# A change to a kernel

A Trainium2 kernel in Tile. Each change is traced through the code before it is run; then its result is given, and at the end why.

## The inputs

From the reference program:

~~~python
D_MODEL = 1024
BATCH = 1
SEQ = 512
DEPTH = 1
DEC_BATCH = 8
DEC_SEQ = 4
PAST_LEN = 4096
PAGE_SIZE = 128
H_A = 4
DK = 256
DV = 512
RET_CHUNK = 128
ROPE_BASE = 10000.0
GM_WIDTH = 1024
GM_GROUPS = 8
GM_GC = GM_WIDTH // GM_GROUPS
GM_CHUNK = 128
D_FF = 4 * D_MODEL
PLE_DIM = 256
EPS = 1e-6
Q_W = H_A * DK
V_W = H_A * DV
IN_SPLITS = (Q_W, Q_W, V_W, V_W, GM_WIDTH, GM_WIDTH, D_MODEL, D_MODEL)
IN_W = sum(IN_SPLITS)
kernel_name = "retnet_gmlp_gated_hybrid_step"
_drawn_inputs = setup_inputs
def setup_inputs(seed: int = 0) -> dict:
    key = jax.random.key(seed)
    ks = jax.random.split(key, 24)
    f = jnp.float32
    def nrm(k, shape, scale):
        return jax.random.normal(k, shape, f) * scale
    def gain(k, shape):
        return 1.0 + 0.05 * jax.random.normal(k, shape, f)
    return {
        "x_prompt": nrm(ks[0], (BATCH, SEQ, D_MODEL), 1.0),
        "x_sample": nrm(ks[1], (DEC_BATCH, DEC_SEQ, D_MODEL), 1.0),
        "p_prompt": nrm(ks[2], (DEPTH, BATCH, SEQ, PLE_DIM), 1.0),
        "p_sample": nrm(ks[3], (DEPTH, DEC_BATCH, DEC_SEQ, PLE_DIM), 1.0),
        "state_ret": nrm(ks[4], (DEPTH, DEC_BATCH, H_A, DK, DV), 0.1),
        "g_mix": gain(ks[5], (DEPTH, D_MODEL)),
        "w_in": nrm(ks[6], (DEPTH, D_MODEL, IN_W), D_MODEL ** -0.5),
        "g_ret": gain(ks[7], (DEPTH, V_W)),
        "w_s": nrm(ks[8], (DEPTH, GM_GROUPS, GM_CHUNK, GM_CHUNK), 0.5 * GM_CHUNK ** -0.5),
        "b_s": 1.0 + 0.01 * jax.random.normal(ks[9], (DEPTH, GM_GROUPS, GM_CHUNK), f),
        "g_gm": gain(ks[10], (DEPTH, GM_WIDTH)),
        "w_br_a": nrm(ks[11], (DEPTH, V_W, D_MODEL), V_W ** -0.5),
        "w_br_b": nrm(ks[12], (DEPTH, GM_WIDTH, D_MODEL), GM_WIDTH ** -0.5),
        "w_o": nrm(ks[13], (DEPTH, D_MODEL, D_MODEL), D_MODEL ** -0.5),
        "g_mlp": gain(ks[14], (DEPTH, D_MODEL)),
        "w_up": nrm(ks[15], (DEPTH, D_MODEL, D_FF), D_MODEL ** -0.5),
        "w_down": nrm(ks[16], (DEPTH, D_FF, D_MODEL), D_FF ** -0.5),
        "g_ple": gain(ks[17], (DEPTH, D_MODEL)),
        "w_pg": nrm(ks[18], (DEPTH, D_MODEL, D_MODEL), D_MODEL ** -0.5),
        "w_pp": nrm(ks[19], (DEPTH, PLE_DIM, D_MODEL), PLE_DIM ** -0.5),
        "g_final": gain(ks[20], (D_MODEL,)),
    }
def setup_inputs(seed=0):
    import zlib
    import numpy as np
    out = dict(_drawn_inputs(seed))
    spreads = {}
    factors = {}
    for name, (base, spread) in spreads.items():
        noise = np.random.default_rng([zlib.crc32(name.encode()), seed]).standard_normal(out[name].shape)
        drawn = base * np.exp(spread * noise) if base else spread * noise
        out[name] = __import__('jax').numpy.asarray(drawn.astype(out[name].dtype))
    for name, factor in factors.items():
        out[name] = (out[name] * factor).astype(out[name].dtype)
    return out
~~~

## The kernel

This version passes the check below. Parts that the changes do not touch are left out, as marked.

~~~python
from collections import deque
from contextlib import ExitStack
import concourse.bass as bass
import concourse.tile as tile
from concourse import mybir
from concourse.masks import make_identity
F32 = mybir.dt.float32
F32R = mybir.dt.float32r
AF = mybir.ActivationFunctionType
ALU = mybir.AluOpType
PSUM = bass.MemoryType.PSUM
P = 128
D = 1024
KD = D // P
LP = 512
NB = 8
LS = 4
NS = NB * LS
T = LP + NS
TH = T // 2
H = 4
DK = 256
DV = 512
PAST = 4096
EPS = 1e-6
GROUPS = 8
SLAB = 1024
N_SLOTS = 62
MORE = (7, 5)
ROOM1 = (4, 3, 0, 3)
ROOM2 = (1, 1, 1, 6)
# ... lines 32 to 38 stand in the diff
VALUES = (1, 2)
AHEAD = (2, 3, 4, 6, 8, 10, 11, 12)
STATE = (4, 5, 6, 8, 10, 12, 13, 14)
PROMPT_STATE = (2, 4)
PROMPT_OUTPUT = (9, 11, 16, 17)
END = (18, 19, 20, 22)
LAST = KD - 4
CHUNKS = ((0, 1), (1, 2), (3, 2), (5, 2), (7, 1))
G_MIX, G_MLP, G_PLE, G_FINAL, G_RET, G_GM = 0, 8, 16, 24, 32, 48
N_G = 56
class Slots:
# ... lines 50 to 52 left out
    def grow(self, pool, n):
        for _ in range(n):
            self.free.append(len(self.pools))
            self.pools.append(pool)
    def get(self, dtype=F32):
        i = self.free.popleft()
        self.count += 1
        t = self.pools[i].tile([P, T], dtype, tag=f"s{i}", name=f"s{i}_{self.count}")
        self.where[id(t)] = (i, t)
        return t
    def put(self, *tiles):
        for t in tiles:
            i, _ = self.where.pop(id(t))
            self.free.append(i)
def halves(ap):
    return ap.rearrange("p (a b) -> p a b", a=2)
def layer(tc, a, o):
    nc = tc.nc
    act, dve, pool, pe = nc.scalar, nc.vector, nc.gpsimd, nc.tensor
    with ExitStack() as ctx:
        enter = ctx.enter_context
        cp = enter(tc.tile_pool(name="const", bufs=1))
        wp = enter(tc.tile_pool(name="weights", bufs=4))
        sp = enter(tc.tile_pool(name="slots", bufs=1))
        head_pools = ExitStack()
        hp = head_pools.enter_context(tc.tile_pool(name="heads", bufs=1))
        psd = [head_pools.enter_context(tc.tile_pool(name="psd", bufs=2, space=PSUM))]
        psm = [head_pools.enter_context(tc.tile_pool(name="psm", bufs=4, space=PSUM))]
        slots = Slots(sp, N_SLOTS)
        get, put = slots.get, slots.put
        pending = []
        def later(n, fn):
            pending.append([n, fn])
        def chores(plan):
            for n, fn, *args in sorted(plan, key=lambda p: p[0]):
                later(n, lambda fn=fn, args=args: fn(*args))
        def tick():
# ... lines 90 to 93 left out
            for _, fn in due:
                fn()
        def split(hi, lo, src):
            act.copy(hi, src)
            dve.tensor_tensor(out=lo, in0=src, in1=hi.bitcast(F32), op=ALU.subtract)
        class Feed:
            def __init__(self):
                self.jobs, self.loaded, self.parts, self.steps = deque(), deque(), deque(), deque()
                self.raws, self.hls, self.busy, self.sums = [], [], 0, None
                self.limit = {"wide": 0, "small": 0, "slots": 2}
            def room(self, pool_, raws, hls, smalls, ahead):
                self.raws = [(pool_, raws)] * raws + self.raws
                self.hls = [(pool_, hls)] * hls + self.hls
                self.limit["wide"] += hls
                self.limit["small"] += smalls
                self.ahead, self.small_pool = ahead, pool_
                self.raw_turn, self.hl_turn = deque(self.raws), deque(self.hls)
            def plan(self, kind, *srcs):
                self.jobs.append((kind, srcs))
            def raw(self):
                pool_, n = self.raw_turn[0]
# ... lines 115 to 121 stand in the diff
                    if self.busy >= len(self.raws) or (fast and not self.limit["small"]):
                        return
                    if fast and self.sums is None:
                        self.sums = self.load_sums(*srcs)
                        continue
                    self.jobs.popleft()
                    if fast:
# ... lines 129 to 140 stand in the diff
                nc.sync.dma_start(t[:, 512:], s1[:, :512])
                pool.dma_start(t, s1, accum_op=ALU.add)
                return t
            def load_pair(self, s0, s1):
                v, t = self.raw(), self.sums
                self.sums = None
                w = self.small_pool.tile([P, 512], F32, tag="raw2", name="raw2", bufs=2)
                nc.sync.dma_start(v, s0)
                nc.sync.dma_start(w, s1[:, 512:])
                return v, t, w
            def wide(self, src, pieces=1):
                pool_, n = self.hl_turn[0]
                self.hl_turn.rotate(-1)
                t = pool_.tile([P, 2 * SLAB], F32R, tag="hl", name="hl", bufs=n)
                for i in range(pieces):
                    c, d = (slice(i * SLAB // pieces + e, (i + 1) * SLAB // pieces + e) for e in (0, SLAB))
                    split(t[:, c], t[:, d], src[:, c])
                return [(t[:, :SLAB], t[:, SLAB:])]
            def small(self, src):
                t = self.small_pool.tile([P, SLAB], F32R, tag="hl2", name="hl2", bufs=self.limit["small"])
                split(t[:, :512], t[:, 512:], src)
                return [(t[:, :512], t[:, 512:])]
            def stay(self, src):
                part = []
                for i in range(2):
                    hi, lo = get(F32R), get(F32R)
                    split(hi[:, :512], lo[:, :512], src[:, i * 512 : (i + 1) * 512])
                    part.append((hi, lo))
                return part
            def expand(self, kind, tiles):
                def done(part, n):
                    self.busy -= n
                    return part
                if kind == "fast":
                    v, t, w = tiles
                    def sums():
                        part = self.wide(t)
                        dve.tensor_tensor(out=t[:, 512:], in0=t[:, 512:], in1=v[:, :512], op=ALU.add)
                        dve.tensor_tensor(out=t[:, :512], in0=t[:, 512:], in1=v[:, 512:], op=ALU.add)
                        return part
                    return [
                        ("wide", lambda: self.wide(v)),
                        ("wide", sums),
                        ("small", lambda: self.small(w)),
                        ("wide", lambda: done(self.wide(t), 2)),
# ... lines 186 to 192 stand in the diff
                        if not self.loaded:
                            self.load()
                        if not self.loaded:
                            return
                        self.steps.extend(self.expand(*self.loaded.popleft()))
                    what, fn = self.steps[0]
                    if sum(p[0] == what for p in self.parts) + held.get(what, 0) >= self.limit[what]:
                        return
                    self.steps.popleft()
                    self.parts.append((what, fn()))
            def take(self, **held):
                self.fill(self.ahead, **held)
                self.load()
                return self.parts.popleft()[1]
        feed = Feed()
        feed.room(wp, *ROOM1)
        def at(w, e):
            n = SLAB // len(w)
# ... lines 211 to 220 left out
        def dense(ps, parts, some=(0, 1), first=True, last=True):
            n = len(parts)
            for i, (wh, wl, xh, xl) in enumerate(parts):
                if i % 2 == 0:
                    tick()
                for j, (w, x) in enumerate(((wh, xh), (wh, xl), (wl, xh))):
                    for s in some:
                        pe.matmul(
# ... lines 229 to 231 left out
                            start=first and i == 0 and j == 0,
# ... lines 233 to 235 left out
        def tile_of(xs):
            w = feed.take()
            ps = Product()
            dense(ps, [(*at(w, k * P), *xs[k]) for k in range(KD)])
            return ps
        lo_half, hi_half = slice(0, TH), slice(TH, T)
        def operand_steps(x0, x1, plain=None):
            res, held, temps = {}, [], []
            def sums():
# ... lines 245 to 247 left out
                dve.scalar_tensor_tensor(
                    out=ta[:, hi_half], in0=ta[:, lo_half], scalar=-1.0, in1=x1[:, hi_half],
                    op0=ALU.mult, op1=ALU.subtract,
                )
            def more_sums():
                ta, tb = temps
                dve.tensor_tensor(out=tb[:, lo_half], in0=x1[:, hi_half], in1=x0[:, hi_half], op=ALU.subtract)
                dve.scalar_tensor_tensor(
                    out=tb[:, hi_half], in0=ta[:, hi_half], scalar=-1.0, in1=x1[:, lo_half],
                    op0=ALU.mult, op1=ALU.subtract,
                )
            def blocks():
                if plain is None:
                    b0, h1, l1 = get(F32R), get(F32R), get(F32R)
                    split(b0[:, lo_half], b0[:, hi_half], x0[:, lo_half])
                    split(h1, l1, x1)
                    held.extend((b0, h1, l1))
                    res["B00"] = b0[:, lo_half], b0[:, hi_half]
                else:
                    (h0, l0), (h1, l1) = plain
# ... lines 268 to 287 left out
        def fast_run(pairs):
            def go(ps, w, c, ops, name, first=False):
                tick()
                for k in range(4):
                    (wh, wl), (xh, xl) = at(w, c * 512 + k * P), ops[k][0][name]
                    for j, (a_, b_) in enumerate(((wh, xh), (wh, xl), (wl, xh))):
                        pe.matmul(ps, a_, b_, start=first and k == j == 0, stop=k == 3 and j == 2,
                                  skip_group_check=True)
            def begin(ops, **held):
                pa, w0 = bank("fa")[:, :TH], feed.take(**held)
                go(pa, w0, 0, ops, "B00", True)
                return pa, w0
            now = begin(pairs[0][0])
            for i, (ops, to) in enumerate(pairs):
                add = isinstance(to, tuple)
                pa, w0 = now
                t0, t1, out = get(), get(), Product()
                pb, pc = out.p
                act.copy(t0[:, lo_half], pa)
                w1 = feed.take(wide=1)
                go(pc, w1, 1, ops, "T1", True)
                if add:
                    x0, x1 = to
                    dve.tensor_tensor(out=x1[:, hi_half], in0=x1[:, hi_half], in1=pc, op=ALU.subtract)
                w3, w2 = feed.take(wide=2), feed.take(wide=2, small=1)
                go(pa, w2, 1, ops, "T2")
                act.copy(t0[:, hi_half], pa)
                if add:
                    dve.tensor_tensor(out=x0, in0=x0, in1=t0, op=ALU.add)
                go(pb, w0, 1, ops, "B10", True)
                go(pa, w1, 0, ops, "T3")
                act.activation(t1[:, hi_half], pa, AF.Copy, scale=-1.0)
                if not add:
                    dve.tensor_tensor(out=t1[:, hi_half], in0=t1[:, hi_half], in1=pc, op=ALU.subtract)
                    act.activation(t1[:, hi_half], t1[:, hi_half], to)
                if i + 1 < len(pairs):
                    now = begin(pairs[i + 1][0], wide=1, small=1)
                go(pa, [w3[0], w3[0]], 0, ops, "T4")
                if add:
                    act.activation(t1[:, lo_half], pa, AF.Copy, scale=-1.0)
                    dve.tensor_tensor(out=x1, in0=x1, in1=t1, op=ALU.add)
                else:
                    act.activation(t1[:, lo_half], pa, to, scale=-1.0)
                go(pc, w2, 0, ops, "B11")
                if add:
                    dve.tensor_tensor(out=halves(x0), in0=halves(x0), in1=out.all, op=ALU.add)
                    put(t0, t1)
                    yield to
                else:
                    dve.tensor_tensor(out=halves(t0), in0=halves(t0), in1=out.all, op=ALU.add)
                    act.activation(t0, t0, to)
                    yield t0, t1
        def first_two(xs, turns):
            w, ps = [feed.take(), feed.take(wide=1)], [Product(), Product()]
            for ks in turns:
                for i in range(2):
                    dense(ps[i], [(*at(w[i], k * P), *xs[k]) for k in ks], first=ks[0] == 0, last=ks[-1] == KD - 1)
            return ps
        def tiles_from(xs):
            yield from first_two(xs, (range(KD - 2), range(KD - 2, KD)))
            for _ in range(2, KD):
                yield tile_of(xs)
        def operand(t):
            hi, lo = get(F32R), get(F32R)
            split(hi, lo, t)
            put(t)
            return hi, lo
        def bank3(ps, pairs, rows=P):
            n = len(pairs)
# ... lines 357 to 369 stand in the diff
            both = two_banks("norm") if len(psd) > 1 and not single else None
            for j, (c0, c1) in enumerate(cols):
                ps = (both[:, j] if both is not None else bank("norm"))[:, : c1 - c0]
                for i, t in enumerate(totals):
                    pe.matmul(ps, ones, t[:, c0 - at0 : c1 - at0], start=i == 0, stop=i == len(totals) - 1)
                mean.append(ps)
            for (c0, c1), ps in zip(cols, mean):
                act.activation(r[:, c0:c1], ps, AF.Sqrt, bias=eps, scale=1.0 / n)
            c = slice(cols[0][0], cols[-1][1])
            dve.reciprocal(r[:, c], r[:, c])
            return r
        def scaled_split(src, g):
            hi, lo = get(F32R), get(F32R)
            act.activation(hi, src, AF.Copy, scale=g)
            dve.scalar_tensor_tensor(
                out=lo, in0=src, scalar=g, in1=hi.bitcast(F32), op0=ALU.mult, op1=ALU.subtract
            )
            return hi, lo
        def plan_branch_a(h):
            for m2 in range(4):
# ... lines 390 to 402 stand in the diff
            for k in range(8):
                feed.plan("plain", a[n][k])
        for n in ("w_up", "w_down"):
            for k in range(8):
                feed.plan("plain", a[n][k])
        def plan_up(f, ks):
            for k in ks:
                feed.plan("fast", a["w_up"][8 * f + k], a["w_up"][8 * f + k + 4])
        def plan_down(f):
            for k in range(0, 8, 2):
                feed.plan("fast", a["w_down"][8 * f + k], a["w_down"][8 * f + k + 1])
# ... lines 414 to 418 left out
        feed.plan("plain", a["w_pp"][0])
        plan_down(3)
        feed.plan("plain", a["w_pp"][1])
        for i in range(KD):
            feed.plan("stay" if i <= LAST else "plain", a["w_pg"][i])
        eps = cp.tile([P, 1], F32, tag="eps", name="eps")
        dve.memset(eps, EPS)
        gcols = cp.tile([P, N_G], F32, tag="gcols", name="gcols")
        nc.sync.dma_start(gcols, a["gcols"])
        ones = cp.tile([P, P], F32, tag="ones", name="ones")
        dve.memset(ones, 1.0)
        ps = bank("warm")
        for _ in range(WARM):
            pe.matmul(ps[:, :P], ones, ones, start=True, stop=True)
        warm = cp.tile([P, 1], F32, tag="warm", name="warm")
# ... lines 434 to 451 stand in the diff
        st_dec = cp.tile([P, H, 4], F32, tag="st_dec", name="st_dec")
        sts = cp.tile([96, H], F32, tag="sts", name="sts")
        maskb = cp.tile([96, NB], F32, tag="maskb", name="maskb")
        dsam = cp.tile([96, H, NS], F32, tag="dsam", name="dsam")
        fold = cp.tile([64, NS], F32, tag="fold", name="fold")
        for t, n in ((st_dec, "st_dec"), (sts, "sts"), (maskb, "maskb"), (dsam, "dsam"), (fold, "fold")):
            nc.sync.dma_start(t, a[n])
        ident = cp.tile([P, P], F32, tag="ident", name="ident")
# ... lines 460 to 468 stand in the diff
            return tile_of(xs)
        def times_r1(ps):
            t = get()
            dve.tensor_tensor(out=halves(t), in0=ps.all, in1=halves(r1s["r"]), op=ALU.mult)
            return t
        def copied(ps):
            t = get()
            act.copy(halves(t), ps.all)
            return t
        def halved(t):
            hi, lo = get(F32R), get(F32R)
            split(hi, lo, t)
            return t, hi, lo
        def pair():
            return [copied(next_in()) for _ in range(2)]
        new_xs = []
        def normalise(k):
            t = xs_raw[k]
            dve.scalar_tensor_tensor(out=t, in0=t, scalar=g(G_MIX, k), in1=r1s["r"], op0=ALU.mult, op1=ALU.mult)
            new_xs.append(operand(t))
# ... lines 489 to 492 left out
        def rotary(o1, o2, r=None):
            if r is not None:
                for t in (o1, o2):
                    dve.tensor_tensor(out=t, in0=t, in1=r, op=ALU.mult)
            b, d = get(), get()
            dve.tensor_tensor(out=d, in0=o1, in1=sin, op=ALU.mult)
            dve.tensor_tensor(out=o1, in0=o1, in1=cos, op=ALU.mult)
            dve.tensor_tensor(out=b, in0=o2, in1=sin, op=ALU.mult)
            dve.tensor_tensor(out=o2, in0=o2, in1=cos, op=ALU.mult)
            dve.tensor_tensor(out=o1, in0=o1, in1=b, op=ALU.subtract)
            dve.tensor_tensor(out=o2, in0=o2, in1=d, op=ALU.add)
            put(b, d)
        acc_a = [None] * KD
        def branch_a(h, ya):
            for m2 in range(4):
                w = feed.take()
                for i in range(2):
                    m = 2 * m2 + i
                    ps = Product()
                    dense(ps, [(*at(w, k * 256 + i * P), *ya[k]) for k in range(4)])
                    if h == 0:
                        acc_a[m] = get()
                    if h == 0:
                        act.copy(halves(acc_a[m]), ps.all)
                    else:
                        dve.tensor_tensor(out=halves(acc_a[m]), in0=halves(acc_a[m]), in1=ps.all, op=ALU.add)
            for y in ya:
                put(*y)
        class Head:
            pass
        def head_tables(c):
# ... lines 524 to 526 left out
            c.qmask = hp.tile([P, NB * NS], F32, tag="qmask", name="qmask")
            q.dma_start(c.qmask, a["qmask"][c.h])
        def queries(c, o1, o2):
            c.qs = hp.tile([P, 2, NS], F32, tag="qs", name="qs")
            c.q, c.qhl = [], []
            for i, t in enumerate((o1, o2)):
                pool.tensor_copy(c.qs[:, i], t[:, LP:])
                hi, lo = get(F32R), get(F32R)
                split(hi, lo, t)
                put(t)
                c.q.append((hi, lo))
            for i in range(2):
                f, hl = get(), get(F32R)
                f3 = f[:, :256].rearrange("p (b s) -> p b s", b=NB)
                hl3 = hl[:, :512].rearrange("p (b s) -> p b s", b=NB)
                dve.tensor_tensor(
                    out=f3,
                    in0=c.qs[:, i, None, :].to_broadcast([P, NB, NS]),
# ... lines 545 to 649 left out
        def state_ahead(c, b):
            km = hp.tile([96, DK], F32R, tag="km", name="km", bufs=2)
            act.activation(km, c.k3.bitcast(F32), AF.Copy, scale=maskb[:, b : b + 1])
            raw = hp.tile([P, 2, DV], F32, tag="state", name="state", bufs=STATES)
            nc.sync.dma_start(raw, a["state"][b, c.h].rearrange("(i p) v -> p i v", i=2))
            parts = []
# ... lines 656 to 660 left out
        def sample_state(c, b):
# ... lines 662 to 665 left out
            km, raw, parts = c.states.pop(b)
# ... lines 667 to 742 left out
        def gates(c):
            c.gate = []
            for m2 in range(2):
                for i in range(2):
                    ps, t = next_in(), get()
                    act.activation(halves(t), ps.all, AF.Sigmoid)
                    dve.scalar_tensor_tensor(
                        out=halves(t), in0=ps.all, scalar=g(G_RET, 4 * c.h + 2 * m2 + i), in1=halves(t),
                        op0=ALU.mult, op1=ALU.mult,
                    )
                    c.gate.append(t)
        before = None
        for h in range(H):
# ... lines 756 to 759 left out
            if h == 0:
                q = [copied(ps) for ps in first_two(xs, [(k,) for k in range(KD)])]
                start_norm()
                r = r1s["r"]
                chores([(2 * j, normalise, j) for j in range(KD)])
                k = [times_r1(next_in()) for _ in range(2)]
# ... lines 766 to 769 left out
            plan = [(n[0], rotary, *k), (n[1], keys, c, *k), (n[2], rotary, *q, r), (n[3], queries, c, *q)]
            n = KEYS[h > 0]
            plan += [(n[0], sample_keys, c), (n[1], keys_by_token, c, 0), (n[2], keys_by_token, c, 1)]
            plan += [(SCORES[h > 0] + j, scores, c, j) for j in range(4)]
            chores(plan)
            if before is not None:
                branch_a(before.h, before.ya)
            if h == H - 1:
# ... lines 778 to 780 left out
            plan = [(n, fn, c, *args) for n, fn, *args in (
# ... lines 782 to 785 left out
            for b in range(NB):
                plan += [(AHEAD[b], state_ahead, c, b), (STATE[b], sample_state, c, b)]
            chores(plan + [(END[3] + m, group_normed, c, m) for m in range(4)])
            gates(c)
            before = c
        gvt = [[None, None] for _ in range(5)]
        def gated_by_token(m, t):
            if m % 4 == 0:
                for x in gvt:
# ... lines 795 to 802 left out
            pe.transpose(pg2[:NS, :P], t[:, LP:], ident)
            put(t)
            cols = slice((m % 4) * P, (m % 4 + 1) * P)
            for j in range(4):
                act.copy(gvt[j][m // 4][:, cols], ps[:, j * P : (j + 1) * P])
            act.copy(gvt[4][m // 4][:NS, cols], pg2[:NS, :P])
        def tiles_in(fn):
            t2 = []
            for _ in range(2):
                ps, t = next_in(), get()
                act.activation(halves(t), ps.all, fn)
                t2.append(t)
            return t2
        x_ops = []
        def x_operands(k):
            x2 = get(), get()
            for i in range(2):
                m = k + 4 * i
                nc.sync.dma_start(x2[i], a["xT"][m * P : (m + 1) * P, :])
                dve.scalar_tensor_tensor(
                    out=x2[i], in0=x2[i], scalar=g(G_MIX, m), in1=r1s["r"], op0=ALU.mult, op1=ALU.mult
                )
            x_ops.append(operands(*x2, (xs[k], xs[k + 4])))
# ... lines 826 to 845 stand in the diff
            )
            pool.affine_select(
# ... lines 848 to 862 stand in the diff
                head_pools.close()
                psd.append(enter(tc.tile_pool(name="psd2", bufs=3, space=PSUM)))
                psm.append(enter(tc.tile_pool(name="psm2", bufs=2, space=PSUM)))
                wp2 = enter(tc.tile_pool(name="weights2", bufs=1))
                feed.room(wp2, *ROOM2)
                slots.grow(enter(tc.tile_pool(name="slots2", bufs=1)), MORE[0])
                gp = ExitStack()
                gm = gp.enter_context(tc.tile_pool(name="gmlp", bufs=1, side="right"))
                wst = gm.tile([P, GROUPS, P], F32, tag="wst", name="wst")
                wss = gm.tile([NS, GROUPS, NB, LS], F32, tag="wss", name="wss")
                bs = gm.tile([P, GROUPS, P], F32, tag="bs", name="bs")
# ... lines 874 to 892 stand in the diff
                c = slice(i * 512, (i + 1) * 512)
                pool.dma_start(ggm[i][:NS, :512], a["ggm"][:, c])
                dve.tensor_tensor(
                    out=ggm[i][:NS, :512], in0=ggm[i][:NS, :512], in1=gvt[4][i][:NS, :512], op=ALU.mult
# ... lines 897 to 911 stand in the diff
            both = two_banks("sp")
            ps, pg2 = both[:, 0], both[:, 1]
            for j in range(4):
                pe.matmul(ps[:, j * P : (j + 1) * P], gvt[j][m // 4][:, cols], wst[:, m], start=True, stop=True)
            pe.matmul(
                pg2[:, :NS], gvt[4][m // 4][:NS, cols], wss[:, m].rearrange("p b t -> p (b t)"), start=True, stop=True
            )
            t = get()
            dve.scalar_tensor_tensor(
# ... lines 921 to 923 left out
                in1=bs[:, m, None, :].to_broadcast([P, 4, P]),
                op0=ALU.mult,
                op1=ALU.add,
            )
            dve.scalar_tensor_tensor(
                out=t[:, LP:].rearrange("p (b n) -> p b n", b=NB),
                in0=pg2[:, :NS].rearrange("p (b n) -> p b n", b=NB),
                scalar=g(G_GM, m),
                in1=bs[:, m, None, :LS].to_broadcast([P, NB, LS]),
                op0=ALU.mult,
                op1=ALU.add,
# ... lines 935 to 942 stand in the diff
            put(*t2)
        for x in gvt:
            put(*x)
        gp.close()
        slots.grow(enter(tc.tile_pool(name="slots3", bufs=1, side="right")), MORE[1])
        def gated(m):
            yb[m] = operand(us[m])
        chores([(1 + 3 * m, gated, m) for m in range(KD)])
        for t2 in fast_run([(x_ops, AF.Sigmoid)] * 4):
# ... lines 952 to 954 left out
        for _, held in x_ops:
            put(*held)
        merged = []
        for m in range(KD):
            ps, t = tile_of(yb), get()
            dve.tensor_tensor(out=halves(t), in0=ps.all, in1=halves(sig_b[m]), op=ALU.mult)
            dve.tensor_tensor(out=t, in0=t, in1=acc_a[m], op=ALU.add)
            put(sig_b[m], acc_a[m])
            merged.append(operand(t))
        for x in yb:
            put(*x)
        hs, hg = [None] * KD, [None] * KD
        total = get()
        for m, ps in enumerate(tiles_from(merged)):
            x = hs[m] = get()
            nc.sync.dma_start(x, a["xT"][m * P : (m + 1) * P, :])
            dve.tensor_tensor(out=halves(x), in0=halves(x), in1=ps.all, op=ALU.add)
            hg[m] = scaled_split(x, g(G_MLP, m))
            add_square(total, x, m == 0)
# ... lines 974 to 976 left out
        def norm2():
            r2s["r"] = inverse_rms([total], D)
            put(total)
        def up(ps, k):
            t = get()
            if k < 2:
                act.activation(halves(t), ps.all, AF.Relu)
                if k == 0:
                    norm2()
                dve.tensor_tensor(out=t, in0=t, in1=r2s["r"], op=ALU.mult)
            else:
                dve.scalar_tensor_tensor(
                    out=halves(t), in0=ps.all, scalar=0.0, in1=halves(r2s["r"]), op0=ALU.max, op1=ALU.mult
                )
            act.activation(t, t, AF.Square)
            return operand(t)
        normed = []
        def normed_operands(k):
            x2 = get(), get()
            for i in range(2):
                m = k + 4 * i
                dve.scalar_tensor_tensor(
                    out=x2[i], in0=hs[m], scalar=g(G_MLP, m), in1=r2s["r"], op0=ALU.mult, op1=ALU.mult
                )
            normed.append(operands(*x2))
# ... lines 1002 to 1005 left out
        for k, ps in enumerate(tiles_from(hg)):
            mid.append(up(ps, k))
# ... lines 1008 to 1011 left out
        for m, ps in enumerate(tiles_from(mid)):
            if m < 2:
                normed_operands(m + 2)
            dve.tensor_tensor(out=halves(hs[m]), in0=halves(hs[m]), in1=ps.all, op=ALU.add)
# ... lines 1016 to 1019 left out
        def make_mid(f, k, t2):
# ... lines 1021 to 1024 left out
            for n, fn in enumerate(steps):
                later(n, fn)
                if n == 2:
                    later(n, lambda: put(*t2))
        def free(ops):
            for _, held in ops:
                put(*held)
        pes = []
        def embedded(i):
# ... lines 1034 to 1036 left out
            later(6, lambda: (split(hi, lo, t), put(t)))
            pes.append((hi, lo))
        ups = {f: [(normed, AF.Relu)] * 4 for f in mids}
        downs = {f: [(mids[f], (hs[2 * i], hs[2 * i + 1])) for i in range(4)] for f in mids}
        order = [("up", 1, k) for k in range(4)]
        for f in (1, 2):
            order += [("up", f + 1, 0)] + [("down", f, k) for k in range(4)] + [("up", f + 1, k) for k in range(1, 4)]
        run = fast_run([{"up": ups, "down": downs}[n][f][k] for n, f, k in order])
        for (n, f, k), t2 in zip(order, run):
            if n == "up":
# ... lines 1047 to 1050 left out
                if f == 3 and k == 1:
                    chores([(2, embedded, 0), (5, embedded, 1)])
            elif k == 3:
                free(mids[f])
                make_mid(f + 1, 0, spare.pop(f + 1))
        for _ in range(8):
# ... lines 1057 to 1059 left out
        def embeds():
            w = feed.take()
            for m in range(4):
                t, ps = get(), Product()
                dense(ps, [(*at(w, k * 512 + m * P), *pes[k]) for k in range(2)])
                act.copy(halves(t), ps.all)
                pps.append(t)
        embeds()
        hg = [None] * KD
        total = get()
        for i, t2 in enumerate(fast_run(downs[3])):
            for m in (2 * i, 2 * i + 1):
                hg[m] = scaled_split(hs[m], g(G_PLE, m))
                add_square(total, hs[m], m == 0)
# ... lines 1074 to 1077 left out
        wgs, r3, finish = [], None, None
        class Half:
            def __init__(self, area, i, s):
                self.p = {s: area[:, i, :TH]}
        def gate_tiles(s, ms, turns=(range(KD),)):
            areas = [two_banks("pg") for _ in range(0, len(ms), 2)]
            ws = []
            for m in ms:
                if s == 0:
                    wgs.append(feed.take(wide=max(0, m - LAST - 1)))
                ws.append(wgs[m])
            for ks in turns:
                for i, w in enumerate(ws):
                    dense(
                        Half(areas[i // 2], i % 2, s), [(*at(w, k * P), *hg[k]) for k in ks], (s,),
                        first=ks[0] == 0, last=ks[-1] == KD - 1,
                    )
            return areas
        quarters = [(i * TH // 2, (i + 1) * TH // 2) for i in range(4)]
        for s in range(2):
            half = slice(s * TH, (s + 1) * TH)
            order = [*range(KD)] if s == 0 else [*range(LAST + 1, KD), *range(LAST + 1)]
            todo, squares = [], None
            for i in range(0, KD, 2):
# ... lines 1102 to 1107 stand in the diff
                if r3 is None:
                    r3 = inverse_rms([total], D, single=True)
                    put(total)
                if finish:
                    finish()
                    finish = None
                end = s == 1 and i == KD - 2
                t, sq = get(), get()
                x2 = [(t[:, j * TH : (j + 1) * TH], sq[:, j * TH : (j + 1) * TH], m) for j, m in enumerate(ms)]
                if not end:
                    both = r3[:, None, half].to_broadcast([P, 2, TH])
                    dve.tensor_tensor(out=halves(t), in0=area, in1=both, op=ALU.mult)
                    act.activation(t, t, AF.Sigmoid)
                for j, (t1, sq1, m) in enumerate(x2):
# ... lines 1122 to 1128 stand in the diff
                        dve.tensor_tensor(out=t1[:, p], in0=t1[:, p], in1=pps[m][:, c], op=ALU.mult)
                        dve.tensor_tensor(out=hs[m][:, c], in0=hs[m][:, c], in1=t1[:, p], op=ALU.add)
                        if m == order[-1]:
                            dve.tensor_tensor(out=sq1[:, p], in0=hs[m][:, c], in1=hs[m][:, c], op=ALU.mult)
                        else:
                            act.activation(sq1[:, p], hs[m][:, c], AF.Square)
                put(t)
                if i == 0:
                    squares = sq
                elif i < KD - 2:
                    dve.tensor_tensor(out=squares, in0=squares, in1=sq, op=ALU.add)
                    put(sq)
                else:
                    dve.tensor_tensor(
                        out=squares[:, :TH], in0=squares[:, :TH], in1=squares[:, TH:], op=ALU.add
                    )
                    dve.tensor_tensor(out=squares[:, :TH], in0=squares[:, :TH], in1=sq[:, :TH], op=ALU.add)
                if s:
                    for m in ms:
# ... lines 1148 to 1151 left out
            def finish(s=s, half=half, squares=squares, sq=sq):
                scaled = {}
                for m in (2, 5):
                    scaled[m] = get()
                    act.activation(scaled[m][:, half], hs[m][:, half], AF.Copy, scale=g(G_FINAL, m))
# ... lines 1157 to 1161 left out
                for m0, n in CHUNKS:
                    yt = get()
                    y = yt[:, : n * TH].rearrange("p (m t) -> p m t", m=n)
                    for i in range(n):
                        m = m0 + i
                        if m in scaled:
                            dve.tensor_tensor(out=y[:, i], in0=scaled[m][:, half], in1=r4[:, half], op=ALU.mult)
                            put(scaled[m])
                        else:
                            dve.scalar_tensor_tensor(
                                out=y[:, i], in0=hs[m][:, half], scalar=g(G_FINAL, m), in1=r4[:, half],
                                op0=ALU.mult, op1=ALU.mult,
# ... lines 1174 to 1179 left out
def _tables(np):
# ... lines 1181 to 1185 left out
    gam = 1.0 - 2.0 ** (-5.0 - np.arange(H))
    p = np.arange(P)
    scale = DK**-0.5
    c = np.arange(LP)
    diff = c[None, :] - p[:, None]
    dtab = np.zeros((H, P, 640))
    dtab[:, :, P:] = np.where(diff >= 0, gam[:, None, None] ** np.maximum(diff, 0), 0.0) * scale
    st = gam[None, :, None] ** (LP - 1 - P * np.arange(4)[None, None, :] - p[:, None, None]) * scale
    s = np.arange(NS)
    r = np.arange(96) % NS
    sts = gam[None, :] ** (LS - 1 - r % LS)[:, None] * scale
    maskb = (r[:, None] // LS == np.arange(NB)[None, :]) * 1.0
    qm = (s[None, :] // LS == np.arange(NB)[:, None]) * gam[:, None, None] ** (s % LS + 1)
    qmask = np.broadcast_to(qm.reshape(H, 1, NB * NS), (H, P, NB * NS))
    same = (r[:, None] // LS == s[None, :] // LS) & (r[:, None] <= s[None, :])
    same &= (np.arange(96) // NS != 1)[:, None]
    dsam = np.where(same[:, None, :], gam[None, :, None] ** np.maximum(s[None, :] - r[:, None], 0)[:, None, :], 0.0)
    fold = np.concatenate([np.eye(NS), np.eye(NS)])
# ... lines 1204 to 1215 left out
def kernel(**inputs):
# ... lines 1217 to 1225 left out
    w_in = x["w_in"][0]
# ... lines 1227 to 1267 left out
~~~

## The check

Each version is built for the chip and then run in the instruction-level simulator with its race detector on. The run must end, and the outputs must be finite and agree with the reference within bounds. A version can fail by a data race, a semaphore race, a deadlock, NaN or inf, wrong values, a read of memory that it has not written, or a refusal by the build. The simulator fills memory that was never written with NaN and refuses most reads of bytes that still belong to an earlier tile. Tile gives a tile its slot at its first write; tiles of one tag take their slots in the order in which the code first writes them, while other ready work may be reordered; a deadlock over slots is found when the kernel is built.

## Change 1, to the kernel above

~~~diff
--- before.py
+++ after.py
@@ -32,7 +32,6 @@
 DMA_SCRATCH = 4096
 STATES = 5
 WARM = 12
-FIRST = (0, 4)
 QK = ((7, 8, 9, 10), (0, 2, 4, 7))
 KEYS = ((11, 16, 17), (11, 21, 22))
 SCORES = (16, 16)
@@ -115,7 +114,17 @@
                 self.raw_turn.rotate(-1)
                 self.busy += 1
                 return pool_.tile([P, SLAB], F32, tag="raw", name="raw", bufs=n)
-            def load(self, pieces=1):
+            def begin(self, n):
+                self.first = []
+                for _ in range(n):
+                    kind, srcs = self.jobs.popleft()
+                    self.first.append((self.raw(), srcs[0]))
+                    self.loaded.append((kind, [self.first[-1][0]]))
+            def piece(self, i, queue):
+                c = slice(i * SLAB // 4, (i + 1) * SLAB // 4)
+                for t, src in self.first:
+                    queue.dma_start(t[:, c], src[:, c])
+            def load(self):
                 while self.jobs:
                     kind, srcs = self.jobs[0]
                     fast = kind == "fast"
@@ -129,12 +138,8 @@
                         self.loaded.append((kind, self.load_pair(*srcs)))
                         continue
                     t = self.raw()
-                    for i in range(pieces):
-                        c = slice(i * SLAB // pieces, (i + 1) * SLAB // pieces)
-                        nc.sync.dma_start(t[:, c], srcs[0][:, c])
+                    nc.sync.dma_start(t, srcs[0])
                     self.loaded.append((kind, [t]))
-                    if pieces > 1:
-                        return
             def load_sums(self, s0, s1):
                 t = self.raw()
                 nc.sync.dma_start(t[:, :512], s0[:, :512])
@@ -186,7 +191,7 @@
                     ]
                 if kind == "stay":
                     return [("slots", lambda: done(self.stay(tiles[0]), 1))]
-                return [("wide", lambda: done(self.wide(tiles[0], 2 if kind == "halves" else 1), 1))]
+                return [("wide", lambda: done(self.wide(tiles[0], 4 if kind == "pieces" else 1), 1))]
             def fill(self, n, **held):
                 while len(self.parts) < n:
                     if not self.steps:
@@ -357,13 +362,14 @@
             for i, (c, ah, al, bh, bl) in enumerate(pairs):
                 for j, (u, v) in enumerate(((ah, bh), (ah, bl), (al, bh))):
                     pe.matmul(ps[:rows, c], u, v, start=i == 0 and j == 0, stop=i == n - 1 and j == 2)
-        def add_square(total, src, first):
+        pin = tc.keep_in_program_order
+        def add_square(total, src, first, order=lambda ins: ins):
             if first:
-                act.activation(total, src, AF.Square)
+                order(act.activation(total, src, AF.Square))
             else:
                 t = get()
-                act.activation(t, src, AF.Square)
-                dve.tensor_tensor(out=total, in0=total, in1=t, op=ALU.add)
+                order(act.activation(t, src, AF.Square))
+                order(dve.tensor_tensor(out=total, in0=total, in1=t, op=ALU.add))
                 put(t)
         def inverse_rms(totals, n, cols=((0, TH), (TH, T)), at0=0, single=False):
             r, mean = get(), []
@@ -390,13 +396,12 @@
                 feed.plan("plain", a["w_br_a"][4 * h + m2])
         for h in range(H):
             for i in range(12):
-                feed.plan("halves" if h == 0 and i < 2 else "plain", a["w_in"][12 * h + i])
+                feed.plan("pieces" if h == 0 and i < 2 else "plain", a["w_in"][12 * h + i])
                 if h and i == 3:
                     plan_branch_a(h - 1)
         for i in range(48, 56):
             feed.plan("plain", a["w_in"][i])
-            if i == 51:
-                plan_branch_a(H - 1)
+        plan_branch_a(H - 1)
         for i in range(56, 80, 2):
             feed.plan("fast", a["w_in"][i], a["w_in"][i + 1])
         for n in ("w_br_b", "w_o"):
@@ -434,18 +439,20 @@
         act.activation(warm, eps, AF.Sqrt)
         def g(base, k):
             return gcols[:, base + k : base + k + 1]
+        feed.begin(2)
         xs_raw, xs = [], []
         for k in range(KD):
             t = get()
             nc.sync.dma_start(t, a["xT"][k * P : (k + 1) * P, :])
             xs_raw.append(t)
             xs.append(scaled_split(t, g(G_MIX, k)))
-            if k in FIRST:
-                feed.load(2)
-            if k == 1:
-                feed.fill(1)
-            if k == FIRST[1] + 1:
+            if k % 2 == 0:
+                feed.piece(k // 2, nc.sync)
+            if k == 0:
                 feed.fill(2)
+        total = get()
+        for k in range(KD):
+            add_square(total, xs_raw[k], k == 0, pin)
         cos, sin = get(), get()
         nc.sync.dma_start(cos, a["cos"])
         nc.sync.dma_start(sin, a["sin"])
@@ -460,9 +467,6 @@
         make_identity(nc, ident)
         r1s = {}
         def start_norm():
-            total = get()
-            for k in range(KD):
-                add_square(total, xs_raw[k], k == 0)
             r1s["r"] = inverse_rms([total], D)
             put(total)
         def next_in():
@@ -826,20 +830,15 @@
             put(*x2)
             if k == 3:
                 put(r1s["r"])
-        def after(t, x):
-            act.copy(t[:1, :1], x[:1, :1])
-        def spatial_weights(x):
-            after(wst[:, 0], x)
-            nc.sync.dma_start(wst, a["wsT"])
+        def spatial_weights():
+            pin(nc.sync.dma_start(wst, a["wsT"]))
             pool.affine_select(
                 out=wst, in_=wst, pattern=[[0, GROUPS], [1, P]], base=0, channel_multiplier=-1,
                 compare_op=ALU.is_ge, fill=0.0,
             )
-        def sample_weights(x):
-            after(bs[:, 0], x)
-            nc.sync.dma_start(bs, a["bs"])
-            after(wss[:, 0, 0], x)
-            nc.sync.dma_start(wss, a["wsS"])
+        def sample_weights():
+            pin(nc.sync.dma_start(bs, a["bs"]))
+            pin(nc.sync.dma_start(wss, a["wsS"]))
             pool.affine_select(
                 out=wss, in_=wss, pattern=[[0, GROUPS], [4, NB], [1, LS]], base=0, channel_multiplier=-1,
                 compare_op=ALU.is_ge, fill=0.0,
@@ -848,15 +847,14 @@
                 out=wss, in_=wss, pattern=[[0, GROUPS], [-4, NB], [0, LS]], base=0, channel_multiplier=1,
                 compare_op=ALU.is_ge, fill=0.0,
             )
-        def statistics(i):
-            for j in range(5):
-                n = P if j < 4 else NS
-                dve.bn_stats(out=stats[:n, j, i], in_=gvt[j][i][:n, :512])
+        def statistics(i, j):
+            n = P if j < 4 else NS
+            pin(dve.bn_stats(out=stats[:n, j, i], in_=gvt[j][i][:n, :512]))
         def moments():
             for j in range(5):
                 n = P if j < 4 else NS
                 dve.bn_aggr(out=mv[:n, j], in_=stats[:n, j])
-            act.activation(mv[:, :, 1], mv[:, :, 1], AF.Sqrt, bias=eps, scale=1.0)
+            pin(act.activation(mv[:, :, 1], mv[:, :, 1], AF.Sqrt, bias=eps, scale=1.0))
             dve.reciprocal(mv[:, :, 1], mv[:, :, 1])
         for m in range(0, KD, 2):
             if m == 4:
@@ -874,19 +872,19 @@
                 stats = gm.tile([P, 5, 2, 6], F32, tag="bn", name="bn")
                 mv = gm.tile([P, 5, 2], F32, tag="mv", name="mv")
                 dve.memset(mv, 1.0)
-                branch_a(before.h, before.ya)
                 chores([(1 + 4 * k, x_operands, k) for k in range(4)])
+                spatial_weights()
             for i, t in enumerate(tiles_in(AF.Gelu)):
                 later(2 * i + 2, lambda m=m + i, t=t: gated_by_token(m, t))
             if m == 4:
-                later(2, lambda: statistics(0))
+                chores([(3 + 2 * j, statistics, 0, j) for j in range(5)])
         def layer_norm(j):
             n = P if j < 4 else NS
             for i in range(2):
                 x = gvt[j][i][:n, :512]
-                dve.tensor_scalar(
+                pin(dve.tensor_scalar(
                     out=x, in0=x, scalar1=mv[:n, j, 0:1], scalar2=mv[:n, j, 1:2], op0=ALU.subtract, op1=ALU.mult
-                )
+                ))
         def sample_gates():
             ggm = get(), get()
             for i in range(2):
@@ -897,15 +895,6 @@
                 )
                 pool.dma_start(o["gm_v"][:, c], ggm[i][:NS, :512])
             put(*ggm)
-        us = []
-        chores([(7, statistics, 1), (9, moments)] + [(12 + 3 * j, layer_norm, j) for j in range(5)])
-        later(26, sample_gates)
-        for u2 in fast_run([(x_ops, AF.Gelu)] * 4):
-            us += u2
-            if len(us) == 2:
-                spatial_weights(us[0])
-            if len(us) == 4:
-                sample_weights(us[2])
         yb = [None] * KD
         def spatial(m):
             cols = slice((m % 4) * P, (m % 4 + 1) * P)
@@ -935,8 +924,16 @@
             )
             dve.tensor_tensor(out=us[m], in0=t, in1=us[m], op=ALU.mult)
             put(t)
+        sample_weights()
+        chores([(5 + j // 2, statistics, 1, j) for j in range(5)] + [(8, moments)])
+        chores([(9 + j, layer_norm, j) for j in range(5)])
+        branch_a(before.h, before.ya)
+        later(6, sample_gates)
+        us = []
+        for u2 in fast_run([(x_ops, AF.Gelu)] * 4):
+            us += u2
+            chores([(1 + 3 * i, spatial, len(us) - 2 + i) for i in range(2)])
         sig_b = []
-        chores([(1 + 3 * m, spatial, m) for m in range(KD)])
         for m, t2 in enumerate(fast_run([(x_ops, AF.Sigmoid)] * 4)):
             for i in range(2):
                 dve.tensor_tensor(out=acc_a[2 * m + i], in0=acc_a[2 * m + i], in1=t2[i], op=ALU.mult)
@@ -1102,6 +1099,8 @@
                 ms = order[i : i + 2]
                 if s == 0 and i == 0:
                     todo = list(gate_tiles(s, order[:4], (range(KD - 2), range(KD - 2, KD))))
+                elif s and i == KD - 2:
+                    todo = [*gate_tiles(s, ms[:1]), *gate_tiles(s, ms[1:])]
                 elif not todo:
                     todo = gate_tiles(s, ms)
                 area = todo.pop(0)[:, :, :TH]
@@ -1122,7 +1121,8 @@
                     for c0, c1 in quarters[2:] if end and j else ((s * TH, (s + 1) * TH),):
                         c, p = slice(c0, c1), slice(c0 - s * TH, c1 - s * TH)
                         if end:
-                            dve.tensor_tensor(out=t1[:, p], in0=area[:, j, p], in1=r3[:, c], op=ALU.mult)
+                            ps = todo[0] if j else area
+                            dve.tensor_tensor(out=t1[:, p], in0=ps[:, 0, p], in1=r3[:, c], op=ALU.mult)
                             act.activation(t1[:, p], t1[:, p], AF.Sigmoid)
                             if j and c1 == T:
                                 act.activation(warm, t1[:, TH - 1 : TH], AF.Sqrt)
~~~

### Trace

1. The diff hunk by hunk.
   - Constants: `FIRST` goes.
   - `Feed.begin`, `Feed.piece`, `load`: two tag `raw` tiles are registered as loaded, and quarters of 256 columns are loaded by separate calls.
   - `expand`: kind `pieces` calls `wide(..., 4)`, tags `raw` and `hl`.
   - `add_square`: an `order` argument, `pin`, and one more slot held early.
   - Plans: `w_in` 0 and 1 become `pieces`; the last branch A plan follows `w_in` 55.
   - Start: `begin(2)`, pieces at even k, `fill(2)` at k = 0, squares before cos and sin.
   - `start_norm`: its squares move out.
   - gMLP: `after` is removed; `wst`, `bs`, `wss` loads are pinned; statistics are split by j; `layer_norm` is pinned; `branch_a`, `sample_gates` and `spatial` are rescheduled.
   - Tail: the last two gate tiles get an area each, and `ps[:, 0, p]` replaces `area[:, j, p]`.

2. `begin(2)` run by hand. `room(wp, *ROOM1)` with (4, 3, 0, 3) gives four raws, three hls, `limit["wide"] = 3`, and ahead 3. Which jobs are at the head of the queue? The first plans printed for the head loop are h = 0, i = 0 and 1, both `pieces`. Each is popped, `self.raw()` sets `busy` to 1 then 2, and `loaded` gets `("pieces", [tile])` twice. No DMA is issued here. The tiles exist by name only; a slot comes at first write.

3. The load loop, trip k = 0. After the xT load and `scaled_split`, `feed.piece(0, nc.sync)` runs `queue.dma_start(t[:, c], src[:, c])` with c = 0:256 for both tiles. Then, in the same trip, `feed.fill(2)` runs. What has been written to each raw tile at that point in the code? Columns 0:256 only.

4. `fill(2)` by hand. `parts` is empty and `steps` is empty. `loaded` holds two entries, so neither `self.load()` is reached. `self.steps.extend(self.expand(*self.loaded.popleft()))` gives one `wide` step. The limit test is 0 >= 3 (nothing in `held`), so the step goes on to `self.parts.append((what, fn()))`. Is `fn()` deferred until the pieces exist? No: it is called in that line, not through `later`. It evaluates `self.wide(tiles[0], 4)`.

5. `wide(src, 4)` by hand, with SLAB 1024. i = 0: c = 0:256, d = 1024:1280, and `split` reads src 0:256, which piece 0 wrote. i = 1: `split(t[:, c], t[:, d], src[:, c])` reads src 256:512 through `act.copy(hi, src)` and again through `dve.tensor_tensor(... in0=src ...)`. i = 2 reads 512:768. i = 3 reads 768:1024. The second job does the same on the second tile, so `parts` reaches length 2.

6. Who writes columns 256:1024 under those tiles? Trip k = 2 calls `piece(1)` (256:512), k = 4 calls `piece(2)` (512:768), and k = 6 calls `piece(3)` (768:1024). All three come after the reads in code order. Dependencies are built from the access history in code order, so the later DMAs become writes after reads, held behind the copies. A favourable schedule cannot turn them into producers. The last trip, k = 7, does nothing for the feed. No second `wide` of these tiles follows, because both entries have left `loaded`.

7. Could those bytes hold something valid? The two raw tiles are the first two users of their four `raw` slots in `weights`, and no earlier tile of the tag was written. The bytes have therefore never been written, and `act.copy` on 256:512 reads them. The result would feed `first_two`, whose `feed.take()` hands out these two parts as weights for every k >= 2 (`at(w, k * P)`). The damage is not in unused columns. This suspicion does not close.

8. `add_square` moved early. `total = get()` comes with 24 slots held by xs_raw and xs, so total and one temporary fit in 62. The squares read `xs_raw` before `normalise` overwrites it, as the chores start after `start_norm`. `start_norm` now reads the outer `total`, whose later rebinding to the w_o total happens after the h == 0 call. That closes. `pin` wraps returned instructions through `tc.keep_in_program_order`; what it does is not printed, and nothing rests on it.

9. Plan order against take order. `w_in` 48..55 serve the four `tiles_in` calls, two each. The four branch A slabs are now planned after 55, and `branch_a(before.h, before.ya)` now follows the whole loop. The fast pairs from 56 come next and go to `fast_run([(x_ops, AF.Gelu)] * 4)`. The order matches.

10. gMLP chores. `branch_a` has eight `dense` calls with four parts, hence 2 ticks each and 16 in all. Statistics are due at 5, 5, 6, 6, 7, moments at 8, and layer norms at 9 to 13. The last `gated_by_token` was queued with delay 4, ahead of 5. All normalisation is thus issued before the Gelu run, whose first `spatial` calls come after its first yield. `spatial` is queued with m = 0, 1 after the first yield, up to 6, 7 after the fourth, and each `us[m]` exists by then. `spatial_weights()` follows the `wst` tile call, and its `affine_select` follows the DMA. `sample_weights()` likewise loads `bs` and `wss` before their reads. This closes. Whether `two_banks("sp")` shares banks with `fa` lies in lines left out.

11. The tail. With s = 1 and i = 6, `todo` gets two areas, each written by `Half(areas[0], 0, s)` in bank index 0. `pop(0)` leaves the second in `todo[0]`, and `ps = todo[0] if j else area` reads index 0 of each, columns p inside 0:272. Was `todo` empty beforehand? Each earlier call of s = 1 gives one area, and it is popped, so yes. The read matches the write. VectorE takes one PSUM operand here, since r3 comes from `get()` in SBUF, and the Trainium skill's PSUM page allows one tensor input from PSUM.

12. Weighing. The one fault found is certain on every schedule and lies in the first instructions: `if k == 0: feed.fill(2)` converts all four quarters when only the first has been loaded. It is no race, because the reads are ordered before the later DMAs. The build has no plain reason to stop, as both tiles have a first write. The forecast is a read of never-written SBUF in the split of columns 256:512. The simulator's NaN filling could make the same fault surface as NaN, a less likely label for it.

Verdict before the run: it reads memory that it has not written, or goes out of bounds (chance of passing: 4 in 100).

### Result

The version read memory that it had not written, or went out of bounds.

~~~text
RuntimeError: Attempt to read data for sbuf tensor raw_94 (id: 10) accessed memory that's uninitialized
~~~

## Trying a fix

Steps 4 to 6 and 12 found this: `raw_94` is likely one of the two `feed.begin(2)` tiles, read past column 256 at k = 0. The repair tried here places `feed.fill(2)` after `piece(3)`, issued at k = 6, keeping the quarter loads and quarter splits.

~~~diff
--- before.py
+++ after.py
@@ -449,5 +449,5 @@
             if k % 2 == 0:
                 feed.piece(k // 2, nc.sync)
-            if k == 0:
+            if k == KD - 2:
                 feed.fill(2)
         total = get()
~~~

At k = 6 the four calls of `piece` have written 0:1024 of both tiles before `fill(2)` reads them, so each quarter's split depends on its own load. The two parts and their order are unchanged, and no tile or slot is added. The earlier build reached the simulator, so slot counts look sound. What remains is a second fault hidden behind this read, in the rescheduled gMLP chores, the pinned instructions or the tail areas; the trace found none there. Chance of passing: 86 in 100.

The patched version passed the check.

The pass confirms that the misplaced `feed.fill(2)` was the fault. The message does not say which tile `raw_94` is, but the patch moves only the reads of the two `feed.begin(2)` tiles, so it is one of them. The patched version was not run on a chip. The patch cures the fault and keeps the quarter loads and splits. It gives up having the splits stand before trips 1 to 6 in code order. A call after the loop would also supply the order. The gMLP and tail hunks were not tested alone.

## Why change 1 failed

The rule comes from the code and the check: `fill` calls `wide` at once, and bytes of a tile may be read by `split` only where something earlier in code order has written them.

Before the change, `feed.load(2)` issued both halves of a tile before `feed.fill(1)` or `feed.fill(2)` split it.

A chip would be harmed (not run): three quarters of the first two weight slabs would be split from bytes that are not the weights, and no later line splits them again.

The trace in hindsight. Steps 4 to 6 decided it and hold, and step 7 correctly ruled out an earlier write. Recounts agree: 24 slots, 16 ticks in `branch_a`, statistics at 5, 5, 6, 6, 7, and 272 columns in the tail. The result settles step 12's doubt whether NaN would show first: the uninitialised read did. The unprinted `tc.keep_in_program_order` in step 8 and the banks of `two_banks("sp")` in step 10 were marked as code that is not printed; the pass of the patched version, which keeps both, settles them for the check only.

To carry over. Where a load is cut into pieces issued over several loop trips, check at which trip the consumer is actually called and which pieces have been traced by then; a split that is itself in pieces does not wait for loads written later in the code.
